# A change to a kernel

A Trainium2 kernel in raw Bass. Each change is traced through the code before it is run; then its result is given, and at the end why.

## The inputs

From the reference program:

~~~python
D_MODEL = 2048
BATCH = 1
SEQ = 256
DEPTH = 1
N_META = 16
D_MIX = D_MODEL
D_SC = D_MIX // 2
D_CF = D_MIX - D_SC
SC_WIDTH = 3
CF_WIDTH = 31
D_IN = 3 * D_SC + 2 * D_CF
D_FF = 5632
FFN_RES_SCALE = 0.5
EPS = 1e-6
kernel_name = "hymba_parallel_shortconv_conformer_macaron"
_drawn_inputs = setup_inputs
def setup_inputs(seed: int = 0) -> dict:
    key = jax.random.key(seed)
    ks = jax.random.split(key, 24)
    f32 = jnp.float32
    nrm = lambda k, shape, scale: (jax.random.normal(k, shape, f32) * scale).astype(f32)
    gain = lambda k, shape: 1.0 + 0.05 * jax.random.normal(k, shape, f32)
    L = DEPTH
    return {
        "x": jax.random.normal(ks[0], (BATCH, SEQ, D_MODEL), f32),
        "meta_tokens": nrm(ks[1], (N_META, D_MODEL), 1.0),
        "ffn1_norm": gain(ks[2], (L, D_MODEL)),
        "ffn1_w_gate": nrm(ks[3], (L, D_MODEL, D_FF), D_MODEL ** -0.5),
        "ffn1_w_up": nrm(ks[4], (L, D_MODEL, D_FF), D_MODEL ** -0.5),
        "ffn1_w_down": nrm(ks[5], (L, D_FF, D_MODEL), D_FF ** -0.5),
        "mix_norm": gain(ks[6], (L, D_MODEL)),
        "w_in": nrm(ks[7], (L, D_MODEL, D_IN), D_MODEL ** -0.5),
        "b_in": nrm(ks[8], (L, D_IN), 0.02),
        "conv_sc_w": nrm(ks[9], (L, SC_WIDTH, D_SC), SC_WIDTH ** -0.5),
        "conv_cf_w": nrm(ks[10], (L, CF_WIDTH, D_CF), CF_WIDTH ** -0.5),
        "conv_cf_b": nrm(ks[11], (L, D_CF), 0.02),
        "ln_cf_g": gain(ks[12], (L, D_CF)),
        "ln_cf_b": nrm(ks[13], (L, D_CF), 0.02),
        "w_out": nrm(ks[14], (L, D_MIX, D_MODEL), D_MIX ** -0.5),
        "ffn2_norm": gain(ks[15], (L, D_MODEL)),
        "ffn2_w_gate": nrm(ks[16], (L, D_MODEL, D_FF), D_MODEL ** -0.5),
        "ffn2_w_up": nrm(ks[17], (L, D_MODEL, D_FF), D_MODEL ** -0.5),
        "ffn2_w_down": nrm(ks[18], (L, D_FF, D_MODEL), D_FF ** -0.5),
        "final_norm": gain(ks[19], (D_MODEL,)),
    }
def setup_inputs(seed=0):
    import zlib
    import numpy as np
    out = dict(_drawn_inputs(seed))
    spreads = {}
    factors = {'b_in': 2.828, 'conv_cf_b': 4.561, 'ln_cf_g': 2.959, 'ln_cf_b': 8.0, 'ffn2_norm': 3.503}
    for name, (base, spread) in spreads.items():
        noise = np.random.default_rng([zlib.crc32(name.encode()), seed]).standard_normal(out[name].shape)
        drawn = base * np.exp(spread * noise) if base else spread * noise
        out[name] = __import__('jax').numpy.asarray(drawn.astype(out[name].dtype))
    for name, factor in factors.items():
        out[name] = (out[name] * factor).astype(out[name].dtype)
    return out
~~~

## The kernel

This version passes the check below. Parts that the changes do not touch are left out, as marked.

~~~python
from contextlib import ExitStack
import concourse.bass as bass
from concourse import mybir
ALU = mybir.AluOpType
ACT = mybir.ActivationFunctionType
F32 = mybir.dt.float32
F32R = mybir.dt.float32r
P = 128
EPS = 1e-6
BLOCK = 1024
RING = 4
BANK = 512
SET = 4
def build(nc, x, meta_tokens, ffn1_norm, ffn1_w_gate, ffn1_w_up, ffn1_w_down, mix_norm, w_in, b_in,
          conv_sc_w, conv_cf_w, conv_cf_b, ln_cf_g, ln_cf_b, w_out,
          ffn2_norm, ffn2_w_gate, ffn2_w_up, ffn2_w_down, final_norm, out):
    D = x.shape[2]
    SEQ = x.shape[1]
    META = meta_tokens.shape[0]
    T = META + SEQ
    FF = ffn1_w_gate.shape[2]
    KD = D // P
    KF = FF // P
    DS = conv_sc_w.shape[2]
    KS = DS // P
    SCW = conv_sc_w.shape[1]
    CFW = conv_cf_w.shape[1]
    PAD = CFW - 1 - META
    HALVES = SEQ // P
    ALL = slice(0, T)
    KEPT = slice(META, T)
    G_FF = KF // 2
    G_D = KD // SET
    G_MIX = KS // 2
    G_B = KS // SET
    N_GU = 2 * KD // 4
    N_DOWN = KF // 2
    N_B = KD // 2
    N_OUT = KS // 2
# ... lines 40 to 49 left out
    before = {b[0]: a[0] for a, b in zip(sizes, sizes[1:])}
    with ExitStack() as ctx:
        def sb(name, shape, dt=F32):
            return ctx.enter_context(nc.sbuf_tensor(name, shape, dt))
        def sem(name):
            return ctx.enter_context(nc.semaphore(name))
        ps = ctx.enter_context(nc.psum_tensor("ps", [P, 2 * SET, BANK], F32))
        ROW_BLOCK, BUFFER = T, 4 * T
        sb("to_rows", [P, (192 - nc.sbuf_base) % 256 // 32 * 8])
        x_at = nc.sbuf_base
        sb("x_region", [P, 2 * KD * T])
        a_at = nc.sbuf_base
        sb("a_region", [P, 2 * KF * T])
        gain1 = sb("gain1", [P, KD])
        raw = [sb(f"raw{i}", [P, BLOCK]) for i in range(RING)]
        w_at = nc.sbuf_base
        sb("w_region", [P, 2 * RING * BUFFER])
        assert w_at % 256 == 0 and x_at % 256 == a_at % 256 == 192 and 4 * BUFFER % 256 == 0
        sq = sb("sq", [P, 2, T])
        step = sb("step", [P, 2, T])
        sq_sum = step[:, 0, :]
        rstd = sb("rstd", [P, T])
        tok = sb("tok", [P, 4, HALVES])
        tok_sums = sb("tok_sums", [P, HALVES, G_D])
        t12 = sb("t12", [P, 4, T])
        t1, t2 = t12[:, 0:2, :], t12[:, 2:4, :]
        res = sb("res", [P, KD, T])
        par = sb("par", [P, 4, P])
        ident = sb("ident", [P, P])
        ones = sb("ones", [P, P])
        x_sums, meta_sum = tok[:, 0:3, :].rearrange("p s h -> p h s"), tok[:, 3, 0:1]
        def at(name, offset, shape, dt=F32):
            return nc.alloc_sbuf_tensor_at(name, shape, dt, offset=offset)
        x_hi = at("x_hi", x_at, [P, KD, T], F32R)
        x_lo = at("x_lo", x_at + 4 * KD * T, [P, KD, T], F32R)
        x2_hi = at("x2_hi", x_at + 0, [P, KD, SEQ], F32R)
        x2_lo = at("x2_lo", x_at + 0 + 4 * KD * SEQ, [P, KD, SEQ], F32R)
        def weights(name, rows, pitch, shift):
            n = BLOCK // rows
            lead = shift(0) % 32 // 4
            both = [[at(f"{name}_{part}{s}", w_at + 4 * (BUFFER * (RING * b + s) - lead) + shift(s),
                        [P, rows, pitch], F32R)[:, :, lead:lead + n] for s in range(RING)]
                    for b, part in enumerate(("hi", "lo"))]
            assert all(shift(s) + 4 * ((rows - 1) * pitch + n) <= 4 * BUFFER for s in range(RING))
            return both
        NEAR = SEQ + -(-(SCW - 1) // 4) * 4
        w_rows = weights("w_rows", 4, ROW_BLOCK, lambda s: 0)
# ... lines 97 to 109 left out
        def block_weights(phase, g, i):
            s = slot(phase, g, i)
            if phase in ("gu1", "ag"):
                both = w_rows if isinstance(g, int) and g == 0 else w_class[i // 2]
            elif phase == "down1":
                a, b = down_rows[i]
                both = w_same[a % 4] if b == a + 4 else w_next[a % 4]
            elif phase == "b":
                both = w_kept[b_rows[i][0] % 4]
            else:
                both = w_class[0] if phase in ("cv", "gu2") else w_same[0]
            return both[0][s], both[1][s]
        def raw_rows(phase, s):
            return raw[s][:, :].rearrange("p (c n) -> p c n", c=4 if phase in ("gu1", "ag", "cv", "gu2") else 2)
# ... lines 124 to 144 left out
        ln_sum = at("ln_sum", ln_at, [P, SEQ])
# ... lines 146 to 148 left out
        PRODUCTS = 6
# ... lines 150 to 160 left out
        def param(name, i):
            if name == "ffn1":
                return gain1[:, i:i + 1]
            return par[:, 0, row0[name] + i:row0[name] + i + 1]
        def bias_in(i):
            return par[:, 1, i:i + 1]
        def cf_tap(k, c):
            row = k * KS + c
            return par[:, 2 + row // P, row % P:row % P + 1]
        raw_loaded = [sem(f"raw_loaded{i}") for i in range(RING)]
        hi_ready = sem("hi_ready")
        lo_ready = sem("lo_ready")
        block_used = sem("block_used")
        emptied = sem("emptied")
        gain_loaded, gain_turned, gain_ready = sem("gain_loaded"), sem("gain_turned"), sem("gain_ready")
        par_loaded, x_loaded = sem("par_loaded"), [sem(f"x_loaded{i}") for i in range(4)]
        meta_loaded, meta_turned, meta_ready = sem("meta_loaded"), sem("meta_turned"), sem("meta_ready")
        first_hi, first_lo, x_squared = sem("first_hi"), sem("first_lo"), sem("x_squared")
        first_loaded = [sem("first_loaded0"), sem("first_loaded1")]
        ones_set, ident_zero, ident_set = sem("ones_set"), sem("ident_zero"), sem("ident_set")
        par_turned, par_ready, x_turned = sem("par_turned"), sem("par_ready"), sem("x_turned")
        gain_of = {"start": "ffn1", "down1": "mix", "out_cf": "ffn2"}
        xhi_ready, xlo_ready, sq_ready, sum_ready, stats_done, var_ready, sd_ready, newton = (
            {n: sem(f"{what}_{n}") for n in gain_of}
            for what in ("xhi_ready", "xlo_ready", "sq_ready", "sum_ready", "stats_done", "var_ready",
                         "sd_ready", "newton"))
        silu_ready, prod_ready, ahi_ready, alo_ready = (
            {n: sem(f"{what}_{n}") for n in ("gu1", "gu2")}
            for what in ("silu_ready", "prod_ready", "ahi_ready", "alo_ready"))
        pad_set, sig_ready, z_ready = sem("pad_set"), sem("sig_ready"), sem("z_ready")
        c_ready, cv_ready, sc_step = sem("c_ready"), sem("cv_ready"), sem("sc_step")
        cf_step, ln_added = sem("cf_step"), sem("ln_added")
        cf_first, cf_second, cf_product = sem("cf_first"), sem("cf_second"), sem("cf_product")
        sc_first = sem("sc_first")
# ... lines 195 to 199 left out
        ysc_ready, ysc_hi, ysc_lo = sem("ysc_ready"), sem("ysc_hi"), sem("ysc_lo")
        ln_mean_done, ln_mu_set, centred = sem("ln_mean_done"), sem("ln_mu_set"), sem("centred")
        ln_sq, ln_var_sum, ln_var_done = sem("ln_sq"), sem("ln_var_sum"), sem("ln_var_done")
        ln_folded, gain_halved = sem("ln_folded"), sem("gain_halved")
        ln_var, ln_sd, ln_newton, normed = sem("ln_var"), sem("ln_sd"), sem("ln_newton"), sem("normed")
# ... lines 205 to 209 left out
        def before_block(phase, g, i):
            return block0[phase] + i + n_blocks[phase] * g
        def slot(phase, g, i):
            return (n_blocks[phase] * g + i) % RING if isinstance(g, int) else i % RING
        def turn(phase, g, i):
            if isinstance(g, int):
                return (block0[phase] + n_blocks[phase] * g + i) // RING
            return (block0[phase] + i) // RING + n_blocks[phase] // RING * g
        def banks_before(phase, g):
            return KD + SET * group0[phase] + SET * g
        def previous(phase, g):
            if not isinstance(g, int) or g > 0:
                return phase, g - 1
            return (before[phase], n_groups[before[phase]] - 1) if phase in before else ("", 0)
        def over_all_but_two(engine, phase, body):
            n = n_groups[phase]
            body(0, 0)
            body(1, 1)
            if n > SET:
                with engine.Fori(2, n, 2) as g:
                    body(g, 0)
                    body(g + 1, 1)
            else:
                for g in range(2, n):
                    body(g, g % 2)
        def over_groups(engine, phase, body):
            n = n_groups[phase]
            body(0, 0)
            if n > SET:
                with engine.Fori(1, n - 1, 2) as g:
                    body(g, 1)
                    body(g + 1, 0)
            else:
                for g in range(1, n - 1):
                    body(g, g % 2)
            if n > 1:
                body(n - 1, 1)
        width = {"gu1": T, "down1": T, "ag": T, "cv": NEAR, "b": SEQ, "out_sc": SEQ, "out_cf": SEQ,
                 "gu2": SEQ, "down2": SEQ}
        def tokens(phase):
            return slice(T - width[phase], T)
        STEPS = CFW - 1
# ... lines 252 to 260 left out
        def steps_after(phase, b):
            if phase not in spread or b >= len(spread[phase]):
                return []
            q = first_step[phase] + sum(spread[phase][:b])
            return [(*divmod(i, STEPS), i) for i in range(q, min(q + spread[phase][b], STEPS * KS // 2))]
        out_pieces = [slice(g * BANK, (g + 1) * BANK) for g in range(G_D)]
        wide_pieces = [slice(g * 2 * BANK, (g + 1) * 2 * BANK) for g in range(G_D // 2)]
        HALF_BLOCK = slice(0, 2), slice(2, 4)
# ... lines 269 to 271 left out
            def load_meta():
                for h in range(HALVES):
                    meta_half = meta_tokens[:, h * (D // 2):(h + 1) * (D // 2)]
                    sp.dma_start(m_rows[:, h, :],
                                 meta_half.rearrange("t (c p) -> c t p", p=P)).then_inc(meta_loaded, 16)
            def load_x(i):
                cols = slice(i * (D // 4), (i + 1) * (D // 4))
                sp.dma_start(x_tok[:, :, cols],
                             x[0, :, cols].rearrange("(h p) d -> p h d", p=P)).then_inc(x_loaded[i], 16)
            def load_first(src):
                dst = raw[0][:, :].rearrange("p (c n) -> p c n", c=4)
                for half in range(2):
                    sp.dma_start(dst[:, 2 * half:2 * half + 2, :],
                                 src[:, 2 * half:2 * half + 2, :]).then_inc(first_loaded[half], 16)
                    if half == 0:
                        load_meta()
            def load(phase, g, i, src, n):
                ahead, s = before_block(phase, g, i), slot(phase, g, i)
                if not isinstance(ahead, int) or ahead >= RING:
                    sp.wait_ge(lo_ready, ahead - (RING - 1))
                sp.dma_start(raw[s][:, :].rearrange("p (c n) -> p c n", n=n), src).then_inc(raw_loaded[s], 16)
            def paired(phase, wa, wb, col_a, col_b):
                rows = [w.rearrange("(q c p) n -> q p c n", c=4, p=P) for w in (wa, wb)]
                every_fourth = [w.rearrange("(c q p) n -> q p c n", q=4, p=P) for w in (wa, wb)]
                def body(g, parity):
                    for i in range(n_blocks[phase]):
                        if phase == "gu1" and isinstance(g, int) and g == 0:
                            for q in {0: (0,), 2: (1,), 4: (2, 3)}.get(i, ()):
                                load_x(q)
                        apart = phase in ("gu1", "ag") and not (isinstance(g, int) and g == 0)
                        src = (every_fourth if apart else rows)[i % 2][
                            i // 2, :, :, bass.ds(g * 256 + (col_a, col_b)[i % 2], 256)]
                        if phase == "gu1" and isinstance(g, int) and g == 0 and i == 0:
                            load_first(src)
                        else:
                            load(phase, g, i, src, 256)
                over_groups(sp, phase, body)
            def single(phase, w, first_row):
                rows = w.rearrange("(k c p) n -> k p c n", c=2, p=P)
                def body(g, parity):
                    for i in range(n_blocks[phase]):
                        load(phase, g, i, rows[first_row // (2 * P) + i, :, :, bass.ds(g * 512, 512)], 512)
                        if phase == "down2" and g == 0 and i == RING:
                            sp.wait_ge(block_used, block0["down2"])
                            sp.dma_start(gain_tok[:, :], final_norm.unsqueeze(0).broadcast_to([P, D])
                                         ).then_inc(gain_spread, 16)
                over_groups(sp, phase, body)
            def pairs(phase, w, row_pairs):
                rows = w.rearrange("(k p) n -> p k n", p=P)
                for g in range(n_groups[phase]):
                    for i, (a, b) in enumerate(row_pairs):
                        load(phase, g, i, rows[:, a:b + 1:b - a, bass.ds(g * 512, 512)], 512)
# ... lines 324 to 360 left out
        def _(pe):
            def turn_pair(q):
                if q % 2 == 0:
                    pe.wait_ge(x_loaded[q // 2], 16)
                if q >= 3:
                    pe.wait_ge(emptied, 2 * (q - 2))
                for c in (2 * q, 2 * q + 1):
                    for h in range(HALVES):
                        at_col = c % 2 * SEQ + h * P
                        m = pe.transpose(ps[:, 4 + q % 3, at_col:at_col + P], x_tok[:, h, c * P:(c + 1) * P],
                                         ident[:, :])
                m.then_inc(x_turned, 2)
            def start_between(i):
                if i in (0, 1, 3):
                    for q in {0: (2, 3), 1: (4, 5), 3: (6, 7)}[i]:
                        turn_pair(q)
                if i == 5:
                    pe.wait_ge(par_loaded, 16 * (len(rows0) + 4))
                    pe.wait_ge(emptied, KD)
                    for s in range(4):
                        pe.transpose(ps[:, 4, s * P:s * P + n_rows[s]], par_rows[0:n_rows[s], s, :],
                                     ident[0:n_rows[s], 0:n_rows[s]]).then_inc(par_turned, 1)
            pe.wait_ge(ones_set, 1)
            def keep_warm(n):
                for _ in range(n):
                    pe.matmul(ps[:, 0, 0:P], ones[:, :], ones[:, :], start=True, stop=True)
            keep_warm(7)
            pe.wait_ge(ident_set, 1)
            pe.wait_ge(gain_loaded, 16)
            pe.transpose(ps[:, 3, 0:KD], gain_rows[:, :], ident[0:KD, 0:KD]).then_inc(gain_turned, 1)
            keep_warm(3)
            turn_pair(0)
            pe.wait_ge(meta_loaded, 16 * HALVES)
            for h in range(HALVES):
                m = pe.transpose(ps[:, 7, h * P:(h + 1) * P], m_rows[:, h, :], ident[:, :])
            m.then_inc(meta_turned, 1)
            turn_pair(1)
            keep_warm(4)
            def product(bank, n, w_high, w_low, act_high, act_low, first, last):
                dst = ps[:, bank, 0:n]
                pe.matmul(dst, w_high, act_high, start=first, stop=False)
                pe.matmul(dst, w_high, act_low, start=False, stop=False)
                return pe.matmul(dst, w_low, act_high, start=False, stop=last)
            def start_group(phase, g):
                if phase != "gu1" or not isinstance(g, int) or g > 0:
                    pe.wait_ge(emptied, banks_before(phase, g) - SET)
            def start_block(phase, g, i):
                pe.wait_ge(lo_ready, before_block(phase, g, i) + 1)
            def square_sums(norm, phase):
                pe.wait_ge(sum_ready[norm], 5 if norm == "start" else KD)
                pe.matmul(ps[:, 7, 0:width[phase]], ones[:, :], sq_sum[:, tokens(phase)],
                          start=True, stop=True).then_inc(stats_done[norm], 1)
                pe.wait_ge(stats_done[norm], 1)
            def paired(phase, norm):
                toks = tokens(phase)
                def body(g, parity):
                    first_group = isinstance(g, int) and g == 0
                    start_group(phase, g)
                    if norm and isinstance(g, int) and g == 1:
                        pe.wait_ge(var_ready[norm], 1)
                        if norm == "start":
                            pe.wait_ge(par_ready, 4)
                    for i in range(n_blocks[phase]):
                        s = slot(phase, g, i)
                        opening = norm == "start" and first_group
                        if opening and i == 0:
                            pe.wait_ge(first_lo, 1)
                        else:
                            start_block(phase, g, i)
                        w_hi, w_lo = block_weights(phase, g, i)
                        for j, c in ([(j, c) for j in range(2) for c in range(4)] if phase in ("cv", "gu2")
                                     else [(j, c) for c in range(4) for j in range(2)]):
                                k = i // 2 + 4 * c if phase in ("gu1", "ag") and not first_group else 4 * (i // 2) + c
                                if norm and first_group and i % 2 == 0 and j == 0:
                                    pe.wait_ge(xlo_ready[norm], k + 1)
                                if opening and i == 0 and c == 2 and j == 0:
                                    start_block(phase, g, i)
                                cols = slice(j * P, (j + 1) * P)
                                bank = SET * parity + 2 * (i % 2) + j
                                moving = ((x2_hi[:, k, :], x2_lo[:, k, :]) if phase == "gu2"
                                          else (x_hi[:, k, toks], x_lo[:, k, toks]))
                                m = product(bank, width[phase], w_hi[:, c, cols], w_lo[:, c, cols],
                                            *moving, k == 0, k == KD - 1)
                        m.then_inc(block_used, 1)
                        if norm and first_group and i == (6 if norm == "start" else 3):
                            square_sums(norm, phase)
                        if norm == "start" and first_group:
                            start_between(i)
                over_groups(pe, phase, body)
# ... lines 450 to 482 left out
            def last_group(g):
# ... lines 484 to 487 left out
                def half_block(i, h):
                        s = slot("down2", g, i)
                        toks = slice(h * P, (h + 1) * P)
                        dst = ps[:, HALVES * g + h, :]
                        for c in range(2):
                            k = 2 * i + c
                            w_high, w_low = (w[:, c, :] for w in block_weights("down2", g, i))
                            a_hi, a_lo = a_of["gu2"]
                            pe.matmul(dst, a_hi[:, k, toks], w_high, start=k == 0, stop=False)
                            pe.matmul(dst, a_lo[:, k, toks], w_high, start=False, stop=False)
                            m = pe.matmul(dst, a_hi[:, k, toks], w_low, start=False, stop=k == KF - 1)
                        return m
                split = N_DOWN - RING if g == G_D - 1 else N_DOWN
                for i in range(split):
# ... lines 502 to 507 left out
                    if i == N_DOWN // 2 and g < G_D - 1:
                        if g == 0:
                            pe.wait_ge(emptied, banks_before("down2", 0))
                        for h in range(HALVES):
                            for j in range(SET):
                                m = pe.transpose(ps[:, HALVES * (g + 1) + h, j * P:(j + 1) * P],
                                                 res[:, SET * g + j, META + h * P:META + (h + 1) * P], ident[:, :])
                            m.then_inc(res_turned, 1)
                    if i == N_DOWN // 2 and g == G_D - 1:
                        pe.wait_ge(ident_doubled, 1)
                        for h in range(HALVES):
                            for j in range(SET):
                                pe.matmul(ps[:, HALVES * g + h, j * P:(j + 1) * P],
                                          res[:, SET * g + j, META + h * P:META + (h + 1) * P], ident[:, :],
                                          start=False, stop=False)
                if split < N_DOWN:
                    for h in range(HALVES):
                        for i in range(split, N_DOWN):
                            if h == 0:
                                start_block("down2", g, i)
                            m = half_block(i, h)
                        m.then_inc(tile_done, 1)
            def layernorm_sums(b):
                if b == 6:
                    pe.wait_ge(ln_added, KS)
                    pe.wait_ge(emptied, banks_before("out_sc", 1))
                    pe.matmul(ps[:, 0, SEQ:2 * SEQ], ones[:, :], ln_sum[:, :],
                              start=True, stop=True).then_inc(ln_mean_done, 1)
                    pe.wait_ge(ln_mean_done, 1)
                if b == 10:
                    pe.wait_ge(ln_var_sum, 1)
                    pe.wait_ge(emptied, banks_before("out_sc", 2))
                    pe.matmul(ps[:, SET, SEQ:2 * SEQ], ones[:, :], ln_sum[:, :],
                              start=True, stop=True).then_inc(ln_var_done, 1)
                    pe.wait_ge(ln_var_done, 1)
                if b == 7:
                    pe.wait_ge(ln_mu_set, 1)
                if b == 11:
                    pe.wait_ge(ln_var, 1)
            paired("gu1", "start")
            for g in range(G_D):
                pairs_group("down1", g, down_rows, a1_hi, a1_lo)
            paired("ag", "down1")
            paired("cv", None)
            for g in range(G_B):
                pairs_group("b", g, b_rows, x_hi, x_lo)
            pe.wait_ge(block_used, block0["out_sc"])
            for g in range(G_D):
                single_group("out_sc", g, g % 2, y_hi, y_lo, 0, slice(0, SEQ), KS,
                             ysc_lo, lambda i: i + 1, layernorm_sums)
            for g in range(G_D):
                single_group("out_cf", g, g % 2, y_hi, y_lo, KS, slice(0, SEQ), KS,
                             ycf_lo, lambda i: i // 2 + 1)
            paired("gu2", "out_cf")
# ... lines 562 to 564 left out
        def _(act):
            act.dma_start(gain_rows[0:KD, :], ffn1_norm[0].rearrange("(r p) -> r p", p=P)).then_inc(gain_loaded, 16)
            def high(phase, g, i):
                s = slot(phase, g, i)
                act.wait_ge(raw_loaded[s], 16 * turn(phase, g, i) + (16 if s else 0))
                ahead = before_block(phase, g, i)
                if not isinstance(ahead, int) or ahead >= RING:
                    act.wait_ge(block_used, ahead - (RING - 1))
                act.activation(block_weights(phase, g, i)[0], raw_rows(phase, s), ACT.Copy).then_inc(hi_ready, 1)
            def operand(phase, norm, t):
                toks = tokens(phase)
                act.wait_ge(emptied, 2 * (t // 2) + 2 if norm == "start" else banks_before(norm, 0) + t + 1)
                dst = x2_hi[:, t, :] if phase == "gu2" else x_hi[:, t, toks]
                act.activation(dst, res[:, t, toks], ACT.Copy,
                               scale=param(gain_of[norm], t)).then_inc(xhi_ready[norm], 1)
            def square(phase, norm, t):
                toks = tokens(phase)
                if t >= 2:
                    act.wait_ge(sum_ready[norm], t - 1)
                act.activation(sq[:, t % 2, toks], res[:, t, toks], ACT.Square).then_inc(sq_ready[norm], 1)
            def token_squares(g, h):
                if g < G_D - 1:
                    act.wait_ge(res_added, HALVES * g + h + 1)
                    act.activation(sq_tok[:, h, :], o_tok[:, h, out_pieces[g]], ACT.Square,
                                   accum_out=tok_sums[:, h, g:g + 1]).then_inc(sums_set, 1)
                else:
                    act.activation(sq_tok[:, h, :], ps[:, HALVES * g + h, :], ACT.Square, scale=0.5,
                                   accum_out=tok_sums[:, h, g:g + 1]).then_inc(sums_set, 1)
            def residual(b):
                g, i = divmod(b, N_DOWN)
                if i == N_DOWN // 2 + RING and g < G_D - 1:
                    for h in range(HALVES):
                        act.wait_ge(res_turned, HALVES * g + h + 1)
                        act.activation(o_tok[:, h, out_pieces[g]], ps[:, HALVES * (g + 1) + h, :],
                                       ACT.Copy).then_inc(res_copied, 1)
            def root(norm, phase):
                act.wait_ge(var_ready[norm], 1)
                act.activation(step[:, 1, tokens(phase)], step[:, 0, tokens(phase)],
                               ACT.Sqrt).then_inc(sd_ready[norm], 1)
            def finish(now, phase, g, at_step):
# ... lines 605 to 625 left out
                if phase == "ag" and at_step == 0:
                    act.wait_ge(emptied, read + 4)
                    for j in range(2):
                        act.activation(t2[:, j, :], t2[:, j, :], ACT.Sigmoid,
                                       bias=bias_in(4 * KS + 2 * g + j)).then_inc(sig_ready, 1)
                if phase == "cv" and at_step == 0:
                    act.wait_ge(emptied, read + 2)
                    for j in range(2):
                        act.activation(t1[:, j, 0:NEAR], t1[:, j, 0:NEAR], ACT.Identity,
                                       bias=bias_in(KS + 2 * g + j)).then_inc(c_ready, 1)
                if phase == "cv" and at_step == 1:
                    for c in (2 * g, 2 * g + 1):
# ... lines 638 to 666 left out
            def layernorm(b):
                if b == 10:
                    act.wait_ge(centred, 1)
                    act.wait_ge(ysc_lo, KS // 2)
                    act.activation(y_f[:, :, :], zc[:, :, :], ACT.Square).then_inc(ln_sq, 1)
                if b == 13:
                    act.wait_ge(ln_var, 1)
                    act.activation(step[:, 1, 0:SEQ], step[:, 0, 0:SEQ], ACT.Sqrt).then_inc(ln_sd, 1)
                if b in (16, 18):
                    n = (b - 16) // 2
                    half = slice(SET * n, SET * (n + 1))
                    act.wait_ge(normed, n + 1)
                    for c in range(half.start, half.stop):
                        act.activation(y_f[:, c, :], zc[:, c, :], ACT.Silu, scale=param("ln_g", c),
                                       bias=param("ln_b", c)).then_inc(ycf_ready, 1)
                    act.wait_ge(ycf_ready, half.stop)
                    act.activation(y_hi[:, KS + half.start:KS + half.stop, :], y_f[:, half, :],
                                   ACT.Copy).then_inc(ycf_hi, 1)
            def square_x(h, half):
                act.wait_ge(x_loaded[2 * half + 1], 16)
                act.activation(t12[:, :, :].rearrange("p a t -> p (a t)")[:, 0:D // 2],
                               x_tok[:, h, half * (D // 2):(half + 1) * (D // 2)], ACT.Square,
                               accum_out=x_sums[:, h, half:half + 1]).then_inc(x_squared, 1)
            act.wait_ge(gain_turned, 1)
            act.activation(gain1[:, :], ps[:, 3, 0:KD], ACT.Copy).then_inc(gain_ready, 1)
            act.wait_ge(gain_ready, 1)
            act.wait_ge(first_loaded[0], 16)
# ... lines 694 to 730 left out
            def phase_blocks(phase, norm=None, between=None):
                def body(g, parity):
                    for i in range(n_blocks[phase]):
                        if not (phase == "gu1" and isinstance(g, int) and g == 0):
                            high(phase, g, i)
                        if i in (3, 4, 5):
                            finish(phase, *previous(phase, g), i - 3)
                        if norm and isinstance(g, int) and g == 1 and i == 1:
                            root(norm, phase)
                        if phase in spread:
                            conv_products(phase, n_blocks[phase] * g + i)
                        if between:
                            between(n_blocks[phase] * g + i)
                over_all_but_two(act, phase, body)
# ... lines 745 to 767 left out
        def _(dve):
            dve.memset(ones[:, :], 1.0).then_inc(ones_set, 1)
            def low(phase, g, i):
                s = slot(phase, g, i)
                dve.wait_ge(hi_ready, before_block(phase, g, i) + 1)
                w_hi, w_lo = block_weights(phase, g, i)
                dve.tensor_tensor(w_lo, raw_rows(phase, s), w_hi.bitcast(F32),
                                  ALU.subtract).then_inc(lo_ready, 1)
            def operand(phase, norm, t):
                toks = tokens(phase)
                dve.wait_ge(xhi_ready[norm], t + 1)
                high, low_part = ((x2_hi[:, t, :], x2_lo[:, t, :]) if phase == "gu2"
                                  else (x_hi[:, t, toks], x_lo[:, t, toks]))
                dve.scalar_tensor_tensor(low_part, res[:, t, toks], param(gain_of[norm], t),
                                         high.bitcast(F32), ALU.mult,
                                         ALU.subtract).then_inc(xlo_ready[norm], 1)
            def add_square(phase, norm, t):
                toks = tokens(phase)
                dve.wait_ge(sq_ready[norm], t + 1)
                if t == 0:
                    dve.tensor_copy(sq_sum[:, toks], sq[:, 0, toks]).then_inc(sum_ready[norm], 1)
                else:
                    dve.wait_ge(sum_ready[norm], t)
                    dve.tensor_tensor(sq_sum[:, toks], sq_sum[:, toks], sq[:, t % 2, toks],
                                      ALU.add).then_inc(sum_ready[norm], 1)
            def inverse(sd, y, sd_done, steps):
                dve.wait_ge(sd_done, 1)
                dve.reciprocal(y, sd).then_inc(steps, 1)
            def inverse_root(dst, var, sd, y, q, sd_done, steps):
                inverse(sd, y, sd_done, steps)
                newton_step(dst, var, y, q, steps)
            def newton_step(dst, var, y, q, steps):
                dve.wait_ge(steps, 1)
                dve.tensor_tensor(q, var, y, ALU.mult).then_inc(steps, 1)
                dve.wait_ge(steps, 2)
                dve.tensor_tensor(q, q, y, ALU.mult).then_inc(steps, 1)
                dve.wait_ge(steps, 3)
                dve.tensor_scalar(q, q, -0.5, 1.5, ALU.mult, ALU.add).then_inc(steps, 1)
                dve.wait_ge(steps, 4)
                dve.tensor_tensor(dst, q, y, ALU.mult).then_inc(steps, 1)
                dve.wait_ge(steps, 5)
            def over_two(row, w, n=2):
                return row.unsqueeze(1).broadcast_to([P, n, w])
            def finish(phase, g, at_step):
                if not phase:
# ... lines 813 to 825 left out
                if phase in ("gu1", "gu2"):
# ... lines 827 to 831 left out
                    if at_step == 2:
                        dve.wait_ge(ahi_ready[phase], g + 1)
                        pair = bass.ds(2 * g, 2)
                        dve.tensor_tensor(a_of[phase][1][:, pair, 0:w], t2[:, :, 0:w], a_of[phase][0][:, pair, 0:w].bitcast(F32),
                                          ALU.subtract).then_inc(alo_ready[phase], 1)
                if phase == "ag" and at_step == 1:
                    dve.wait_ge(emptied, read + 4)
# ... lines 839 to 860 left out
                if phase == "b" and at_step == 0:
# ... lines 862 to 870 left out
                    for c in range(SET * g, SET * (g + 1), 2):
                        dve.wait_ge(ysc_hi, c // 2 + 1)
                        dve.tensor_tensor(y_lo[:, c:c + 2, :], y_f[:, c:c + 2, :], y_hi[:, c:c + 2, :].bitcast(F32),
                                          ALU.subtract).then_inc(ysc_lo, 1)
                if phase in ("down1", "out_sc", "out_cf"):
                    if at_step == 0:
# ... lines 877 to 900 left out
            def token_gain(g, h):
                if g == 0 and h == 0:
                    dve.wait_ge(gain_spread, 16)
                    dve.tensor_scalar(gain_tok[:, out_pieces[-1]], gain_tok[:, out_pieces[-1]], 0.5, None,
                                      ALU.mult).then_inc(gain_halved, 1)
                dve.wait_ge(sums_set, HALVES * g + h + 1)
                cols = slice(BANK * g, BANK * (g + 1))
                dve.tensor_tensor(o_tok[:, h, cols], o_tok[:, h, cols], gain_tok[:, cols],
                                  ALU.mult).then_inc(tok_read, 1)
            def conv_adds(phase, b):
                for pair, n, q in steps_after(phase, b):
# ... lines 912 to 915 left out
                    if n < STEPS - 1:
# ... lines 917 to 919 left out
                        if n >= 2:
                            dve.wait_ge(cf_step, q - 1)
                        dve.tensor_tensor(dst, dst, tap_product[:, q % PRODUCTS, :, :],
                                          ALU.add).then_inc(cf_step, 1)
                    else:
                        dve.wait_ge(cf_step, q)
                        dve.tensor_tensor(zc[:, tiles, :], zc[:, tiles, :], zd[:, :, :],
                                          ALU.add).then_inc(cf_step, 1)
                        dve.wait_ge(cf_step, q + 1)
                        for c in (2 * pair, 2 * pair + 1):
                            if c == 0:
                                dve.tensor_copy(ln_sum[:, :], zc[:, 0, :]).then_inc(ln_added, 1)
                            else:
                                dve.wait_ge(ln_added, c)
                                dve.tensor_tensor(ln_sum[:, :], ln_sum[:, :], zc[:, c, :],
                                                  ALU.add).then_inc(ln_added, 1)
            def layernorm(b):
                if b == 8:
                    dve.wait_ge(ln_mean_done, 1)
                    dve.tensor_scalar(ln_mu[:, :], ps[:, 0, SEQ:2 * SEQ], 1.0 / DS, None,
                                      ALU.mult).then_inc(ln_mu_set, 1)
                    dve.wait_ge(ln_mu_set, 1)
                    dve.tensor_tensor(zc[:, :, :], zc[:, :, :], over_two(ln_mu[:, :], SEQ, KS),
                                      ALU.subtract).then_inc(centred, 1)
                if b == 10:
                    dve.wait_ge(ln_sq, 1)
                    dve.tensor_tensor(y_f[:, 0:4, :], y_f[:, 0:4, :], y_f[:, 4:8, :], ALU.add).then_inc(ln_folded, 1)
                    dve.wait_ge(ln_folded, 1)
                    dve.tensor_tensor(y_f[:, 0:2, :], y_f[:, 0:2, :], y_f[:, 2:4, :], ALU.add).then_inc(ln_folded, 1)
                    dve.wait_ge(ln_folded, 2)
                    dve.tensor_tensor(ln_sum[:, :], y_f[:, 0, :], y_f[:, 1, :], ALU.add).then_inc(ln_var_sum, 1)
                if b == 11:
                    dve.wait_ge(ln_var_done, 1)
                    dve.tensor_scalar(step[:, 0, 0:SEQ], ps[:, SET, SEQ:2 * SEQ], 1.0 / DS, EPS, ALU.mult,
                                      ALU.add).then_inc(ln_var, 1)
                if b == 13:
                    inverse(step[:, 1, 0:SEQ], ln_mu[:, :], ln_sd, ln_newton)
                if b == 16:
                    low_y(0)
                    norm_half(1)
            def layernorm_first(b):
                if b == 14:
                    newton_step(ln_rstd[:, :], step[:, 0, 0:SEQ], ln_mu[:, :], sq[:, 1, 0:SEQ], ln_newton)
                    norm_half(0)
                if b == 18:
                    low_y(1)
            def norm_half(n):
                half = slice(SET * n, SET * (n + 1))
                dve.tensor_tensor(zc[:, half, :], zc[:, half, :], over_two(ln_rstd[:, :], SEQ, SET),
                                  ALU.mult).then_inc(normed, 1)
            def low_y(n):
                half = slice(SET * n, SET * (n + 1))
                dve.wait_ge(ycf_hi, n + 1)
                dve.tensor_tensor(y_lo[:, KS + half.start:KS + half.stop, :], y_f[:, half, :],
                                  y_hi[:, KS + half.start:KS + half.stop, :].bitcast(F32),
                                  ALU.subtract).then_inc(ycf_lo, 1)
            def copy_pair(q):
                dve.wait_ge(x_turned, 2 * q + 2)
                dve.tensor_copy(res[:, 2 * q:2 * q + 2, META:T],
                                ps[:, 4 + q % 3, :].rearrange("p (c t) -> p c t", c=2)).then_inc(emptied, 2)
            copy_pair(0)
            dve.wait_ge(meta_turned, 1)
            dve.tensor_copy(res[:, :, 0:META],
                            ps[:, 7, 0:HALVES * P].rearrange("p (c t) -> p c t", t=META)).then_inc(meta_ready, 1)
            copy_pair(1)
            dve.wait_ge(first_hi, 1)
            dve.tensor_tensor(w_rows[1][0][:, HALF_BLOCK[0], :], raw_rows("gu1", 0)[:, HALF_BLOCK[0], :],
                              w_rows[0][0][:, HALF_BLOCK[0], :].bitcast(F32), ALU.subtract).then_inc(first_lo, 1)
            for t in (0, 1):
                operand("gu1", "start", t)
            dve.wait_ge(hi_ready, 1)
            dve.tensor_tensor(w_rows[1][0][:, HALF_BLOCK[1], :], raw_rows("gu1", 0)[:, HALF_BLOCK[1], :],
                              w_rows[0][0][:, HALF_BLOCK[1], :].bitcast(F32), ALU.subtract).then_inc(lo_ready, 1)
            for t in (2, 3):
                operand("gu1", "start", t)
# ... lines 995 to 1002 left out
            dve.wait_ge(ident_set, 1)
            dve.tensor_reduce(sq_sum[:, 0:META], ident[:, :].rearrange("p (c t) -> p t c", t=META),
                              mybir.AxisListType.X, ALU.add).then_inc(sum_ready["start"], 1)
            dve.wait_ge(x_squared, 1 + 2 * HALVES)
            dve.tensor_tensor(x_sums[:, :, 2], x_sums[:, :, 0], x_sums[:, :, 1],
                              ALU.add).then_inc(sum_ready["start"], 1)
            dve.wait_ge(sum_ready["start"], 2)
            dve.tensor_scalar(sq_sum[:, 0:META], sq_sum[:, 0:META], meta_sum, None,
                              ALU.mult).then_inc(sum_ready["start"], 1)
            for h in range(HALVES):
                dve.tensor_scalar(sq_sum[:, META + h * P:META + (h + 1) * P], ident[:, :], x_sums[:, h, 2:3], None,
                                  ALU.mult).then_inc(sum_ready["start"], 1)
            parity_of = [0]
            def phase_blocks(phase, norm=None, between=None, first=None):
                def body(g, parity):
                    parity_of[0] = 1 - parity
                    for i in range(n_blocks[phase]):
                        if not (phase == "gu1" and isinstance(g, int) and g == 0):
                            low(phase, g, i)
                        if first:
                            first(n_blocks[phase] * g + i)
                        at_step = i - 3 if phase == "out_sc" and g == G_D - 1 else i - 2
                        if at_step in (0, 1, 2):
                            finish(*previous(phase, g), at_step)
                        if norm and isinstance(g, int) and g == 0 and i == 7:
                            toks = tokens(phase)
                            dve.wait_ge(stats_done[norm], 1)
                            dve.tensor_scalar(step[:, 0, toks], ps[:, 7, 0:width[phase]], 1.0 / D, EPS,
                                              ALU.mult, ALU.add).then_inc(var_ready[norm], 1)
                        if norm and isinstance(g, int) and g == 1 and i == 1:
                            toks = tokens(phase)
                            inverse_root(rstd[:, toks], step[:, 0, toks], step[:, 1, toks], sq[:, 0, toks],
                                         sq[:, 1, toks], sd_ready[norm], newton[norm])
                        if between:
                            between(n_blocks[phase] * g + i)
                return body
            def run(phase, norm=None, between=None, first=None):
                over_all_but_two(dve, phase, phase_blocks(phase, norm, between, first))
            run("gu1", "start")
            run("down1")
            def ag_between(b):
                if b == 4:
                    dve.memset(z[:, :, 0:PAD], 0.0).then_inc(pad_set, 1)
                conv_adds("ag", b)
            def out_between(b):
                conv_adds("out_sc", b)
                layernorm(b)
# ... lines 1050 to 1086 left out
_INS = ["x", "meta_tokens", "ffn1_norm", "ffn1_w_gate", "ffn1_w_up", "ffn1_w_down", "mix_norm", "w_in",
        "b_in", "conv_sc_w", "conv_cf_w", "conv_cf_b", "ln_cf_g", "ln_cf_b", "w_out",
        "ffn2_norm", "ffn2_w_gate", "ffn2_w_up", "ffn2_w_down", "final_norm"]
def kernel(**inputs):
# ... lines 1091 to 1095 left out
    for name in _INS:
        a = np.ascontiguousarray(inputs[name])
        arrays[f"in_{name}"] = a
        args.append(nc.dram_tensor(f"in_{name}", a.shape, mybir.dt.from_np(a.dtype), kind="ExternalInput").ap())
    out = nc.dram_tensor("out_y", inputs["x"].shape, F32, kind="ExternalOutput").ap()
# ... lines 1101 to 1103 left out
~~~

## The check

Each version is built for the chip and then run in the instruction-level simulator with its race detector on. The run must end, and the outputs must be finite and agree with the reference within bounds. A version can fail by a data race, a semaphore race, a deadlock, NaN or inf, wrong values, a read of memory that it has not written, or a refusal by the build. The simulator fills memory that was never written with NaN and refuses most reads of bytes that still belong to an earlier tile.

## Change 1, to the kernel above

~~~diff
--- before.py
+++ after.py
@@ -65,6 +65,7 @@
         w_at = nc.sbuf_base
         sb("w_region", [P, 2 * RING * BUFFER])
         assert w_at % 256 == 0 and x_at % 256 == a_at % 256 == 192 and 4 * BUFFER % 256 == 0
+        sq_at = nc.sbuf_base
         sq = sb("sq", [P, 2, T])
         step = sb("step", [P, 2, T])
         sq_sum = step[:, 0, :]
@@ -76,10 +77,12 @@
         res = sb("res", [P, KD, T])
         par = sb("par", [P, 4, P])
         ident = sb("ident", [P, P])
-        ones = sb("ones", [P, P])
+        ones = sb("ones", [P, P], F32R)
         x_sums, meta_sum = tok[:, 0:3, :].rearrange("p s h -> p h s"), tok[:, 3, 0:1]
         def at(name, offset, shape, dt=F32):
             return nc.alloc_sbuf_tensor_at(name, shape, dt, offset=offset)
+        sum_hi = at("sum_hi", sq_at, [P, T], F32R)
+        sum_lo = at("sum_lo", sq_at + 4 * T, [P, T], F32R)
         x_hi = at("x_hi", x_at, [P, KD, T], F32R)
         x_lo = at("x_lo", x_at + 4 * KD * T, [P, KD, T], F32R)
         x2_hi = at("x2_hi", x_at + 0, [P, KD, SEQ], F32R)
@@ -177,8 +180,10 @@
         meta_loaded, meta_turned, meta_ready = sem("meta_loaded"), sem("meta_turned"), sem("meta_ready")
         first_hi, first_lo, x_squared = sem("first_hi"), sem("first_lo"), sem("x_squared")
         first_loaded = [sem("first_loaded0"), sem("first_loaded1")]
+        sum_high, sum_low = sem("sum_high"), sem("sum_low")
         ones_set, ident_zero, ident_set = sem("ones_set"), sem("ident_zero"), sem("ident_set")
         par_turned, par_ready, x_turned = sem("par_turned"), sem("par_ready"), sem("x_turned")
+        nth_sum = {"start": 1, "down1": 2, "ln_mean": 3, "ln_var": 4, "out_cf": 5}
         gain_of = {"start": "ffn1", "down1": "mix", "out_cf": "ffn2"}
         xhi_ready, xlo_ready, sq_ready, sum_ready, stats_done, var_ready, sd_ready, newton = (
             {n: sem(f"{what}_{n}") for n in gain_of}
@@ -383,7 +388,7 @@
             pe.wait_ge(ones_set, 1)
             def keep_warm(n):
                 for _ in range(n):
-                    pe.matmul(ps[:, 0, 0:P], ones[:, :], ones[:, :], start=True, stop=True)
+                    pe.matmul(ps[:, 0, 0:P], ones[:, :].bitcast(F32), ones[:, :].bitcast(F32), start=True, stop=True)
             keep_warm(7)
             pe.wait_ge(ident_set, 1)
             pe.wait_ge(gain_loaded, 16)
@@ -406,11 +411,12 @@
                     pe.wait_ge(emptied, banks_before(phase, g) - SET)
             def start_block(phase, g, i):
                 pe.wait_ge(lo_ready, before_block(phase, g, i) + 1)
+            def sum_over_partitions(dst, toks):
+                pe.matmul(dst, ones[:, :], sum_hi[:, toks], start=True, stop=False)
+                return pe.matmul(dst, ones[:, :], sum_lo[:, toks], start=False, stop=True)
             def square_sums(norm, phase):
-                pe.wait_ge(sum_ready[norm], 5 if norm == "start" else KD)
-                pe.matmul(ps[:, 7, 0:width[phase]], ones[:, :], sq_sum[:, tokens(phase)],
-                          start=True, stop=True).then_inc(stats_done[norm], 1)
-                pe.wait_ge(stats_done[norm], 1)
+                pe.wait_ge(sum_low, nth_sum[norm])
+                sum_over_partitions(ps[:, 7, 0:width[phase]], tokens(phase)).then_inc(stats_done[norm], 1)
             def paired(phase, norm):
                 toks = tokens(phase)
                 def body(g, parity):
@@ -529,17 +535,13 @@
                         m.then_inc(tile_done, 1)
             def layernorm_sums(b):
                 if b == 6:
-                    pe.wait_ge(ln_added, KS)
+                    pe.wait_ge(sum_low, nth_sum["ln_mean"])
                     pe.wait_ge(emptied, banks_before("out_sc", 1))
-                    pe.matmul(ps[:, 0, SEQ:2 * SEQ], ones[:, :], ln_sum[:, :],
-                              start=True, stop=True).then_inc(ln_mean_done, 1)
-                    pe.wait_ge(ln_mean_done, 1)
+                    sum_over_partitions(ps[:, 0, SEQ:2 * SEQ], slice(0, SEQ)).then_inc(ln_mean_done, 1)
                 if b == 10:
-                    pe.wait_ge(ln_var_sum, 1)
+                    pe.wait_ge(sum_low, nth_sum["ln_var"])
                     pe.wait_ge(emptied, banks_before("out_sc", 2))
-                    pe.matmul(ps[:, SET, SEQ:2 * SEQ], ones[:, :], ln_sum[:, :],
-                              start=True, stop=True).then_inc(ln_var_done, 1)
-                    pe.wait_ge(ln_var_done, 1)
+                    sum_over_partitions(ps[:, SET, SEQ:2 * SEQ], slice(0, SEQ)).then_inc(ln_var_done, 1)
                 if b == 7:
                     pe.wait_ge(ln_mu_set, 1)
                 if b == 11:
@@ -781,6 +783,11 @@
                 dve.scalar_tensor_tensor(low_part, res[:, t, toks], param(gain_of[norm], t),
                                          high.bitcast(F32), ALU.mult,
                                          ALU.subtract).then_inc(xlo_ready[norm], 1)
+            def split_sum(total, toks, n):
+                dve.tensor_copy(sum_hi[:, toks], total).then_inc(sum_high, 1)
+                dve.wait_ge(sum_high, nth_sum[n])
+                dve.tensor_tensor(sum_lo[:, toks], total, sum_hi[:, toks].bitcast(F32),
+                                  ALU.subtract).then_inc(sum_low, 1)
             def add_square(phase, norm, t):
                 toks = tokens(phase)
                 dve.wait_ge(sq_ready[norm], t + 1)
@@ -790,6 +797,9 @@
                     dve.wait_ge(sum_ready[norm], t)
                     dve.tensor_tensor(sq_sum[:, toks], sq_sum[:, toks], sq[:, t % 2, toks],
                                       ALU.add).then_inc(sum_ready[norm], 1)
+                if t == KD - 1:
+                    dve.wait_ge(sum_ready[norm], KD)
+                    split_sum(sq_sum[:, toks], toks, norm)
             def inverse(sd, y, sd_done, steps):
                 dve.wait_ge(sd_done, 1)
                 dve.reciprocal(y, sd).then_inc(steps, 1)
@@ -933,6 +943,9 @@
                                 dve.wait_ge(ln_added, c)
                                 dve.tensor_tensor(ln_sum[:, :], ln_sum[:, :], zc[:, c, :],
                                                   ALU.add).then_inc(ln_added, 1)
+                            if c == KS - 1:
+                                dve.wait_ge(ln_added, KS)
+                                split_sum(ln_sum[:, :], slice(0, SEQ), "ln_mean")
             def layernorm(b):
                 if b == 8:
                     dve.wait_ge(ln_mean_done, 1)
@@ -948,6 +961,8 @@
                     dve.tensor_tensor(y_f[:, 0:2, :], y_f[:, 0:2, :], y_f[:, 2:4, :], ALU.add).then_inc(ln_folded, 1)
                     dve.wait_ge(ln_folded, 2)
                     dve.tensor_tensor(ln_sum[:, :], y_f[:, 0, :], y_f[:, 1, :], ALU.add).then_inc(ln_var_sum, 1)
+                    dve.wait_ge(ln_var_sum, 1)
+                    split_sum(ln_sum[:, :], slice(0, SEQ), "ln_var")
                 if b == 11:
                     dve.wait_ge(ln_var_done, 1)
                     dve.tensor_scalar(step[:, 0, 0:SEQ], ps[:, SET, SEQ:2 * SEQ], 1.0 / DS, EPS, ALU.mult,
@@ -1012,6 +1027,8 @@
             for h in range(HALVES):
                 dve.tensor_scalar(sq_sum[:, META + h * P:META + (h + 1) * P], ident[:, :], x_sums[:, h, 2:3], None,
                                   ALU.mult).then_inc(sum_ready["start"], 1)
+            dve.wait_ge(sum_ready["start"], 5)
+            split_sum(sq_sum[:, :], ALL, "start")
             parity_of = [0]
             def phase_blocks(phase, norm=None, between=None, first=None):
                 def body(g, parity):
~~~

### Trace

1. Hunks in order.
- `sq_at = nc.sbuf_base` records where `sq` starts.
- `ones` becomes F32R. `sum_hi` and `sum_lo` are placed at `sq_at` and `sq_at + 4 * T`.
- Two semaphores are added, `sum_high` and `sum_low`, with the table `nth_sum` (start 1, down1 2, ln_mean 3, ln_var 4, out_cf 5).
- `keep_warm` bitcasts `ones` to F32.
- `sum_over_partitions` issues two matmuls. `square_sums` waits on `sum_low` and drops its wait on `stats_done`.
- `layernorm_sums` gets the same change at b == 6 (bank 0) and b == 10 (bank 4), and drops the waits on `ln_mean_done` and `ln_var_done`.
- DVE gains `split_sum`, called from `add_square` at t == KD-1, from `conv_adds` at c == KS-1, from `layernorm` at b == 10, and from the opening code.

2. Addresses. T = 272, so `sq` is 2*272*4 = 2176 bytes per partition. `sum_hi` covers bytes 0..1087, which is `sq[:, 0, :]`, and `sum_lo` covers 1088..2175, which is `sq[:, 1, :]`. `w_region` is 8*4352 = 34816 bytes = 136*256, so `sq_at` is a multiple of 256 and 1088 is a multiple of 32. Every 4-byte element is aligned, and nothing grows.

3. Operand kinds. The stationary operand is `ones[:, :]`, F32R [128,128]. The moving operand is F32R [128,272] or [128,256], and the destination is fp32 PSUM. `product` uses the same pairing at width 272. Both outputs of `split_sum` are written through F32R names, and its reads are SBUF tensors starting at partition 0. `keep_warm` has both operands as F32. `ones` is written by `dve.memset(ones[:, :], 1.0)`, and 1.0 survives any rounding to a shorter mantissa. 272 and 256+256 columns stay within one 512-column bank.

4. Arithmetic. hi = rounded total and lo = total - hi, itself rounded. The product ones*hi + ones*lo needs no third term because `ones` has no low part. The error is that of the split products already used for weights. Could the accumulation lose the first half? The first matmul has `start=True` and the second `start=False` on the same columns, with no matmul between. The Trainium skill's PSUM page says a matmul without the first flag adds where the bit is set, and the first matmul has just set it.

5. Counter values. Does DVE execute the five splits in table order? The opening code runs before `run("gu1", ...)`, giving 1. The down1 squares must finish before PE's sum in `ag` group 0, giving 2. ln_mean follows the last conv pair, where c reaches 7, giving 3. `layernorm` b == 10 gives 4. The out_cf squares give 5. Each semaphore has DVE as its only incrementer. `nth_sum[n]` is met only by the matching split, and no increment is inside a run-time loop: out_sc has 4 groups, so `n > SET` is false and it unrolls, while previous groups of `ag` group 0 and `gu2` group 0 are Python integers. The calls in `finish` are left out, but the waits `sum_ready[norm], t` fix the order of t.

6. Start split. `sum_ready["start"]` gets reduce 1, x_sums 2, META scale 3, two halves 4 and 5. `dve.wait_ge(sum_ready["start"], 5)` precedes the copy, so DVE's read of `step[:, 0]` sees landed data. Could ACT have scratch in `sq` then? `wait_ge(x_squared, 1 + 2 * HALVES)` orders all five ACT squarings before it, including whichever lies in left-out lines. After `sum_high` reaches 1, the low part reads `sum_hi`. This wait matters, since the DVE page says the drain does not make a same-engine read-after-write safe.

7. Who overwrites `sum_hi` after start? `inverse_root` in gu1 group 1 writes `sq[:, 0]` and `sq[:, 1]` on DVE. Before it, at g == 0, i == 7, DVE waits `stats_done[norm]` at 1, incremented by the second matmul. Matmuls complete in program order, so both reads are done.

8. down1 split. ACT writes `sq[:, 0]` for t = 14 and `sq[:, 1]` for t = 15, and DVE adds both. `dve.wait_ge(sum_ready[norm], KD)` at 16 covers both adds, so neither the overwrite of row 0 nor of row 1 meets a pending read. ACT has no t = 16. PE reads `toks` of width 272. DVE waits `stats_done` before rewriting `step[:, 0]`, and PE's sum itself followed `sum_low`, hence the split's read of the total. For out_cf the same code uses columns 16..271 on both sides.

9. ln_mean split. The earlier user visible is newton in `ag` group 1, ended by `dve.wait_ge(steps, 5)`, so its reads of rows 0 and 1 are finished. The split waits `ln_added` at 8 for `ln_sum`. Does PE at b == 6 need something DVE does only at b == 8? The split is in `conv_adds`, called before `layernorm(b)`, and directly after the eighth `ln_added`, which PE awaited before. DVE needs only its own increments in between, so no cycle is formed.

10. ln_var split. It overwrites `sum_hi`, read by PE for ln_mean. DVE waited `ln_mean_done` at b == 8, so the read is over. It also rewrites `ln_sum`, which the third split read, and that same wait follows `sum_low` 3. `ln_var_sum` at 1 orders the new total. Later newton at b == 14 writes `sq[:, 1]`, and b == 11 has waited `ln_var_done`. ACT's out_cf squares write both rows without a wait at t = 0 and 1. ACT earlier waits `ln_var` at b == 13, which follows `ln_var_done`, and `normed`, which follows newton's use of row 1.

11. Removed PE waits. What relied on `stats_done`? Bank 7 is next used in group 1, parity 1, after `start_block`'s wait on `lo_ready`, whose group 1 counts DVE adds only after its read of bank 7 at g == 0, i == 7. Bank 0 at columns 256..511 is read by DVE at b == 8 of its own count; PE's group 2 writes bank 0 from b = 8, after `ln_mu_set` at b == 7. Bank 4 is read for `ln_var`; group 3 starts at b = 12, after `ln_var` at b == 11. `start=True` at b == 6 clears all bank 0 bits, but group 0's partial sums were emptied under `banks_before("out_sc", 1)`, and group 1 uses banks 4..7. At b == 10, group 1 is emptied and group 2 uses banks 0..3.

12. Replaced PE waits. Bank 7 before the down1 sum held down1 group 3; its emptying fed the residual and then the squares counted by `sum_ready`. DVE waits that at 16 before `sum_low`, so the chain holds. At start, bank 7's meta copy lies before the same chain as previously used, now lengthened only by the split.

13. Deadlock at the start sum: PE waits after block 6 for `sum_low` 1, and DVE issues the split before its phase loop, depending on `x_squared` and `ident_set`. This is the same position as the old fifth increment.

14. Unseen uses: left-out lines might use `sq` or `ones` by name, for example in conv scratch or on another engine. Nothing printed shows one that meets the new writes. The printed list holds roughly 90 semaphores, and the change adds two more.

15. Weighing. No step found a fault. The riskiest new access is `sum_lo`/`sum_hi` written over `sq` while PE may still read them; it is closed by DVE's `wait_ge(stats_done[norm], 1)`, `wait_ge(ln_mean_done, 1)` and `wait_ge(ln_var_done, 1)`. The forecast is a pass, with the remaining doubt in left-out uses of `sq` and in builder handling of the F32R memset.

Verdict before the run: it passes the check (chance of passing: 84 in 100).

### Result

The version was refused by the build.

~~~text
AssertionError: memset: ap has dtype dt.float32r, which MEMSET cannot write (the compiler back end fails NEFF generation with NCC_IXCG864, an ISA check); memset a float32 bitcast of the access pattern instead, ap.bitcast(dt.float32), which fills it with the constant's float32 bits (a float32r matmul truncates the low 12 mantissa bits of whatever the tile holds)
  line 1118, in kernel: build(nc, *args, out)
  line 769, in build: @block.vector
  line 771, in _: dve.memset(ones[:, :], 1.0).then_inc(ones_set, 1)
~~~

## Trying a fix

The message refuses `dve.memset(ones[:, :], 1.0)`: the access pattern has dtype float32r, which MEMSET cannot write. The line that set it off is `ones = sb("ones", [P, P], F32R)`; before the change `ones` was F32 and the same memset built. Step 3 looked at this memset and asked only whether 1.0 survives rounding, not whether the instruction may have that output dtype. A repair can fill the same bytes through an F32 view and keep the F32R name for the two matmuls of `sum_over_partitions`. The bits of 1.0 have a zero mantissa, so cutting the low 12 bits leaves 1.0. Bitcasting at the memset is one line and leaves the declaration and both moving halves alone. The other printed memset, on `z[:, :, 0:PAD]`, is not touched by the change, and `keep_warm` already bitcasts.

~~~diff
--- before.py
+++ after.py
@@ -769,5 +769,5 @@
         @block.vector
         def _(dve):
-            dve.memset(ones[:, :], 1.0).then_inc(ones_set, 1)
+            dve.memset(ones[:, :].bitcast(F32), 1.0).then_inc(ones_set, 1)
             def low(phase, g, i):
                 s = slot(phase, g, i)
~~~

The memset now has an F32 output over the same 128 by 128 elements, so the refusal goes and `ones_set` counts as before. `sum_hi` and `sum_lo` are written by `tensor_copy` and `tensor_tensor`, not by MEMSET; the kernel's other low parts are already F32R outputs of `tensor_tensor`. No space or count changes. What remains is a second fault hidden by the build stop: a left-out use of `ones` or `sq`, or a race over the rows of `sq`. The waits make that unlikely. Chance of passing: 86 in 100.

The patched version passed the check.

The run confirms that the memset was the only bar to this check; the patched version was not run on a chip. The patch cures the fault and gives up no part of the change and no overlap. A float32 `ones` with an F32R name placed over its bytes by `at` was not tried. The forecast's "other low parts" is too wide: `x_lo` and `x2_lo` are written by `scalar_tensor_tensor`.

## Why change 1 failed

The type of the access pattern that an instruction writes must be one that its opcode may write, whether or not the value is exact; without a bitcast, that type is the tile's declared type. The rule that decides the case, which output type a memset may have, comes from the message. Before the change `ones = sb("ones", [P, P])` was float32, so the same line was legal.

On a chip. The build refuses this version, so no program exists and nothing reaches a chip.

The trace in hindsight. Step 3 answered whether the value is right, and assumed that the output type was allowed. Step 15 named "builder handling of the F32R memset" as remaining doubt but gave it little weight.

The printed code gave a warning though not the rule. Every other printed write to an F32R tile is an `activation`, `tensor_tensor`, `scalar_tensor_tensor` or `tensor_copy`; the memset of `ones` was the only one of its kind, and it became so through the retyping. `keep_warm` was given bitcasts while the memset was not. The deciding steps on addresses, accumulation, counter values and the removed waits (2, 4, 5 and 11) hold, and the patched version, which leaves all of those lines as they were, passed.

To carry over. When a change retypes an existing tile to float32r, list every instruction that writes it and check that opcode's allowed output types, apart from whether the value is exact. By the message, MEMSET cannot write float32r, even the constant 1.0, but it may fill the same bytes through a float32 bitcast.
